# A change to a kernel

A Trainium2 kernel in Tile for eight cores. Each change is traced through the code before it is run; then its result is given, and at the end why.

## The inputs

From the reference program:

~~~python
D_MODEL = 1024
BATCH = 1
SEQ = 2048
DEPTH = 2
CHUNK = 64
N_EVEN = (DEPTH + 1) // 2
N_ODD = DEPTH // 2
A_WIDTH = D_MODEL // 2
A_HEAD_DIM = 128
A_HEADS = A_WIDTH // A_HEAD_DIM
A_SUB = 8
A_NSUB = CHUNK // A_SUB
B_WIDTH = D_MODEL // 2
B_HEAD_DIM = 64
B_HEADS = B_WIDTH // B_HEAD_DIM
B_DECAY_LORA = 64
B_ICL_LORA = 64
B_VRES_LORA = 32
C_WIDTH = D_MODEL
C_BLOCKS = 4
C_BLOCK_DIM = C_WIDTH // C_BLOCKS
C_CONV = 4
C_POW = 8.0
EVEN_SPLITS = (A_WIDTH, 2 * A_WIDTH, 3 * A_WIDTH, 4 * A_WIDTH, 4 * A_WIDTH + B_WIDTH, 4 * A_WIDTH + 2 * B_WIDTH, 4 * A_WIDTH + 3 * B_WIDTH, 4 * A_WIDTH + 4 * B_WIDTH)
EVEN_COLS = 4 * A_WIDTH + 5 * B_WIDTH
ODD_COLS = 2 * C_WIDTH
DEEPNORM_ALPHA = (2.0 * DEPTH) ** 0.25
DEEPNORM_BETA = (8.0 * DEPTH) ** -0.25
LN_EPS = 1e-5
RMS_EPS = 1e-6
B_GN_EPS = B_HEAD_DIM * 1e-5
kernel_name = 'hybrid_hgrn2_rwkv7_rglru_deepnorm_encoder'
_first_inputs = setup_float32
_narrow_inputs = setup_float32
~~~

The reference program's inputs, by name, type and shape, before any split over the cores:

~~~text
x: bfloat16 [1, 2048, 1024]
c: bfloat16 [1, 1024]
ada_w: bfloat16 [2, 1024, 3072]
ada_b: bfloat16 [2, 3072]
ln_g: bfloat16 [2, 1024]
ln_b: bfloat16 [2, 1024]
ev_w_in: bfloat16 [1, 1024, 4608]
ev_w_out: bfloat16 [1, 1024, 1024]
a_lb_logits: bfloat16 [1, 512]
a_norm_g: bfloat16 [1, 512]
b_mu: bfloat16 [1, 5, 512]
b_w0: bfloat16 [1, 512]
b_w1: bfloat16 [1, 512, 64]
b_w2: bfloat16 [1, 64, 512]
b_a0: bfloat16 [1, 512]
b_a1: bfloat16 [1, 512, 64]
b_a2: bfloat16 [1, 64, 512]
b_kk: bfloat16 [1, 512]
b_ka: bfloat16 [1, 512]
b_rk: bfloat16 [1, 8, 64]
b_gn_g: bfloat16 [1, 512]
b_gn_b: bfloat16 [1, 512]
b_vmu: bfloat16 [0, 512]
b_v0: bfloat16 [0, 512]
b_v1: bfloat16 [0, 512, 32]
b_v2: bfloat16 [0, 32, 512]
od_w_in: bfloat16 [1, 1024, 2048]
od_conv_w: bfloat16 [1, 4, 1024]
od_conv_b: bfloat16 [1, 1024]
od_wa: bfloat16 [1, 4, 256, 256]
od_ba: bfloat16 [1, 4, 256]
od_wx: bfloat16 [1, 4, 256, 256]
od_bx: bfloat16 [1, 4, 256]
od_lam: bfloat16 [1, 1024]
od_w_out: bfloat16 [1, 1024, 1024]
~~~

## The kernel

This version passes the check below. Parts that the changes do not touch are left out, as marked.

~~~python
import ml_dtypes
import numpy as np
import concourse.bass as bass
from concourse import mybir
from concourse.libnrt import PhysicalAddress, get_dma_mask_from_physical
from concourse.replica_groups import logical_to_physical_core_id
ACT = mybir.ActivationFunctionType
ALU = mybir.AluOpType
AX = mybir.AxisListType
BF = mybir.dt.bfloat16
F32 = mybir.dt.float32
U16 = mybir.dt.uint16
GROUPS = [list(range(8))]
SQRT2 = 2.0 ** 0.5
EXPM05 = float(np.exp(-0.5))
LEVELS_A = (1, 2, 4, 8, 16)
LEVELS_B = (1, 2, 4, 8, 16, 32, 64)
def input_shard_spec():
    ax = ("core_a", "core_b", "hbm")
    r = {"ada_w": (None, None, ax), "ada_b": (None, ax), "b_rk": (None, ax, None), "b_w2": (None, None, ax), "b_a2": (None, None, ax)}
    for nm in ("b_w0", "b_a0", "b_kk", "b_ka", "b_gn_g", "b_gn_b"):
        r[nm] = (None, ax)
    return r
def _constants():
# ... lines 25 to 44 left out
    cf = np.concatenate([eye, np.tile((np.arange(8) % 2)[None, :], (128, 1))], 1).astype(np.float32)
    return c16.astype(ml_dtypes.bfloat16), cu, cf
def kernel(tc, ins, outs):
    nc = tc.nc
    V, S, G, T = nc.vector, nc.scalar, nc.gpsimd, nc.tensor
    pid = nc.partition_id()
    head = pid // 2
    par = pid % 2
    c16n, cun, cfn = _constants()
    def tt(out, a, b, op=ALU.mult, e=None):
        (e or V).tensor_tensor(out=out, in0=a, in1=b, op=op)
    def ts(out, a, s1, s2=None, op0=ALU.mult, op1=ALU.add, e=None):
        if s2 is None:
            (e or V).tensor_scalar(out=out, in0=a, scalar1=s1, scalar2=None, op0=op0)
        else:
            (e or V).tensor_scalar(out=out, in0=a, scalar1=s1, scalar2=s2, op0=op0, op1=op1)
    def stt(out, a, s, b, op0=ALU.mult, op1=ALU.add):
        V.scalar_tensor_tensor(out=out, in0=a, scalar=s, in1=b, op0=op0, op1=op1)
    def act(out, a, f, bias=None, scale=None):
        kw = {}
        if bias is not None:
            kw["bias"] = bias
        if scale is not None:
            kw["scale"] = scale
        S.activation(out=out, in_=a, func=f, **kw)
    from contextlib import ExitStack
    with ExitStack() as es:
        sp = es.enter_context(tc.sbuf_pool(name="sp", bufs=1))
        CLS = [(2064, 13), (4224, 10), (8192, 4), (16384, 4)]
        CLSA = [(2048, 8), (4608, 2)]
        SHARED = ("GT", "hp", "wl", "gAt0", "gAt1", "yc", "yn", "CAH", "cxa", "tr", "sin")
        class Pool:
            def __init__(self, cls, pre):
                self.cls, self.pre = cls, pre
            def tile(self, shape, dt, name=None, tag=None):
                n = 4 if dt == F32 else 2
                for d in shape[1:]:
                    n *= d
                if name in SHARED:
                    flat = sp.tile([128, 512], BF, name=name, tag="c1024", bufs=6)
                    v = flat[0:shape[0], 0:n // 2]
                    v = v.bitcast(dt) if dt != BF else v
                    nm = "abcdef"[:len(shape) - 1]
                    return v.rearrange("p (" + " ".join(nm) + ") -> p " + " ".join(nm), **{a: d for a, d in zip(nm, shape[1:])}) if len(shape) > 2 else v
                if n <= 1024:
                    return sp.tile(list(shape), dt, name=name, **({"tag": tag} if tag else {}))
                for sz, bufs in self.cls:
                    if n <= sz:
                        flat = sp.tile([128, sz // 2], BF, name=name, tag=f"{self.pre}{sz}", bufs=bufs)
                        v = flat[0:shape[0], 0:n // 2]
                        if dt != BF:
                            v = v.bitcast(dt)
                        if len(shape) > 2:
                            nm = "abcdef"[:len(shape) - 1]
                            v = v.rearrange("p (" + " ".join(nm) + ") -> p " + " ".join(nm), **{a: d for a, d in zip(nm, shape[1:])})
                        return v
                raise ValueError((name, n))
        cp = sb = Pool(CLS, "c")
# ... lines 103 to 105 left out
        def sml(dt=F32, shape=(128, 512)):
            return pz.tile(list(shape), dt, name="sml", tag="sml")
        def smlA(dt=F32, shape=(128, 512)):
            return pa.tile(list(shape), dt, name="smlA", tag="smlA")
        def big(shape=(128, 512), f=None):
            return [(f or sml)(shape=shape) for _ in range(2)]
        def sa_(shape, dt=BF, name="t"):
            return ap_.tile(list(shape), dt, name=name)
        def st(shape, dt=BF, name="t"):
            return sb.tile(list(shape), dt, name=name)
        ld_ = nc.sync.dma_start
        la_ = nc.scalar.dma_start
        cT = cp.tile([128, 8], BF, name="cT")
        SM1 = cp.tile([14, 128], BF, name="SM1")
        cI = cp.tile([128, 128], BF, name="cI")
        ada = cp.tile([128, 2, 8, 384], BF, name="ada")
        xo = cp.tile([128, 2, 1024], BF, name="xo")
        VR = cp.tile([8, 2, 64], BF, name="VR")
# ... lines 124 to 133 left out
        wB = cp.tile([128, 8, 4, 64], BF, name="wB")
        wl = cp.tile([128, 4, 2, 64], BF, name="wl")
        wz = cp.tile([128, 8, 512], BF, name="wz")
        lo2 = cp.tile([128, 64], BF, name="lo2")
        c16 = cp.tile([128, c16n.shape[1] - 128], BF, name="c16")
        cf = cp.tile([128, cfn.shape[1]], F32, name="cf")
        cu = cp.tile([128, cun.shape[1]], U16, name="cu")
# ... lines 141 to 150 left out
        def loads_after_mod0(mo):
            V.tensor_copy(out=wB[0:1, 0, 0, 0:1], in_=mo[0:1, 0:1])
            with tc.manual_schedule(engines={mybir.EngineType.SP}):
                for q in range(4):
                    ld_(out=wB[:, :, q, :], in_=evB[q][:, :, bass.ds(pid * 64, 64)])
        ident = cI[:]
# ... lines 157 to 163 left out
        epsc = cp.tile([128, 3], F32, name="epsc")
# ... lines 165 to 167 left out
        def sqrt_warm(after):
            w = cp.tile([1, 2], F32, name="warm")
            ts(w[:, 0:1], after, 0.0, 1.0)
            act(w[:, 1:2], w[:, 0:1], ACT.Sqrt)
        psm = sml(BF, (128, 16))
        T.transpose(psm[:, 0:14], SM1[:], ident[0:14, 0:14])
        sm1 = cp.tile([128, 14], BF, name="sm1")
        V.tensor_copy(out=sm1[:], in_=psm[:, 0:14])
        adab = sm1[:, 0:6].rearrange("p (l g) -> p l g", l=2)
        muz = sm1[:, 6:14].rearrange("p (q m) -> p q m", q=2)
        cth = cp.tile([128, 8], F32, name="cth")
        cond = cp.tile([128, 8], BF, name="cond")
# ... lines 180 to 184 left out
        def mod_send(l):
# ... lines 186 to 189 left out
            mo = cp.tile([128, 4], F32, name=f"mo{l}")
# ... lines 191 to 194 left out
            me = cp.tile([128, 8, 4], F32, name=f"me{l}")
# ... lines 196 to 200 left out
        def mod_recv(l):
            md = cp.tile([128, 24], F32, name=f"md{l}")
            V.tensor_copy(out=md[:].rearrange("p (r i) -> p r i", i=3), in_=mes[l][:, :, 0:3])
            ts(md[:, 8:24], md[:, 8:24], 1.0, op0=ALU.add)
            mods[l] = md
            return md
        mod_send(0)
        md = mod_recv(0)
        hTo = cp.tile([128, 8, 2, 128], BF, name="hTo")
# ... lines 210 to 221 left out
        HH = [cp.tile([128, 2, 8, 2, 2, 128], BF, name=f"H{q}") for q in range(2)]
        H = [HH[q // 2][:, q % 2] for q in range(4)]
        hall = cp.tile([128, 8, 2, 2, 128], BF, name="hall")
        hp = st([128, 2, 2, 128], name="hp")
        wA = cp.tile([128, 8, 4, 128], BF, name="wA")
        gnb = cp.tile([128, 2, 64], BF, name="gnb")
        ang = cp.tile([128, 128], BF, name="ang")
        SM2 = cp.tile([80, 128], BF, name="SM2")
        wo = [None, None]
        lnr = cp.tile([128, 2, 2, 1024], BF, name="lnr")
        V.tensor_copy(out=lo2[0:1, 0:1], in_=hTo[0:1, 7, 0, 0:1])
# ... lines 233 to 236 left out
        PEQ = {mybir.EngineType.PE}
        ORD = tc.manual_schedule(engines={mybir.EngineType.PE, mybir.EngineType.Activation, mybir.EngineType.DVE, mybir.EngineType.Pool})
        rst = cp.tile([128, 8, 128], BF, name="rst")
        G.memset(rst[:], 1.0)
        G.memset(rst[:, :, 0:1], 0.0)
        U = [st([128, 1032], name=f"U{q}") for q in range(3)]
        for q in range(3):
            G.memset(U[q][0:64, 0:1], 0.0)
        flag = cp.tile([128, 1], F32, name="flag")
        zero8 = cp.tile([128, 8], F32, name="zero8")
        V.memset(zero8[:], 0.0)
        ORD.__enter__()
        with tc.collective(replica_groups=GROUPS, shared_outs=[h[:] for h in H] + [hall[:]], sems=5) as cc:
# ... lines 250 to 254 left out
            wl1 = cp.tile([128, 2, 4, 2, 64], BF, name="wl1")
# ... lines 256 to 283 left out
        vf = cp.tile([128, 8], F32, name="vf")
        V.tensor_copy(out=vf[:], in_=psv[:])
        V.tensor_copy(out=wA[0:1, 0, 0, 0:1], in_=hp[0:1, 0, 0, 0:1])
# ... lines 287 to 304 left out
        om = cp.tile([128, 3], F32, name="om")
        ts(om[:], vf[:, 0:3], -1.0, 1.0)
        nkk = cp.tile([128, 1], F32, name="nkk")
        ts(nkk[:], vf[:, 5:6], -1.0)
        half = cp.tile([128, 4], F32, name="half")
# ... lines 310 to 313 left out
        Y = st([128, 16, 128], name="Y")
        Q = st([128, 16, 128], name="Q")
        G.tensor_copy(out=Y[:], in_=idb)
        G.memset(Q[:], 0.0)
        DGb = ap_.tile([128, 8, 32], BF, name="DGb")
        PT = sa_([128, 8, 128], name="PT")
        G.memset(DGb[:], 0.0)
        G.memset(PT[:], 0.0)
        P = [[[sml() for n in range(2)] for c in range(2)], [[(sml, smlA)[c]() for n in range(2)] for c in range(2)]]
        def bpass(pr_, ks):
            for k in ks:
                for c in range(2):
                    for n in range(2):
                        T.matmul(P[pr_][c][n][:], lhsT=wB[:, k, 2 * pr_:2 * pr_ + 2, :].rearrange("p q n -> p (q n)"),
                                 rhs=H[k // 2][:, 4 * n:4 * n + 4, k % 2, c, :], start=(k == 0), stop=(k == 7))
# ... lines 329 to 331 left out
        def evac(q, c, n, e):
            pr_, lo = {1: (0, 0), 2: (0, 64), 0: (1, 0), 3: (1, 64)}[q]
            src = P[pr_][c][n][lo:lo + 64, :]
            dst = graw[64 * c:64 * c + 64, 512 * n:512 * n + 512] if q == 3 else U[q][64 * c:64 * c + 64, 1 + 512 * n:513 + 512 * n]
            if e is S:
                act(dst, src, ACT.Copy)
            else:
                e.tensor_copy(out=dst, in_=src)
        def halo_(q):
            V.tensor_copy(out=U[q][64:128, 0:1], in_=U[q][0:64, 1024:1025])
# ... lines 342 to 361 left out
        def lerp(q):
            tmp = st([128, 1024], name="lerp_t")
            ts(tmp[:], U[q][:, 0:1024], vf[:, q:q + 1])
            stt(rkv[q][:], U[q][:, 1:1025], om[:, q:q + 1], tmp[:])
# ... lines 366 to 390 left out
        qh = sa_([128, 8, 128], name="qh")
# ... lines 392 to 397 left out
        def qf_mm(qi):
            pps = []
            for n in range(2):
                pp = sml()
                for k in range(8):
                    T.matmul(pp[:], lhsT=wA[:, k, qi, :], rhs=H[k // 2][:, 4 * n:4 * n + 4, k % 2, bass.ds(par, 1), :].rearrange("p r c t -> p r (c t)"),
                             start=(k == 0), stop=(k == 7))
                pps.append(pp)
            return pps
# ... lines 407 to 410 left out
        V.tensor_tensor_scan(out=Bcf, data0=rst[:].rearrange("p j t -> p (j t)"), data1=ld[:], initial=0.0, op0=ALU.mult, op1=ALU.add)
        cm = cp.tile([128, 8], F32, name="cm")
        V.tensor_copy(out=cm[:], in_=Bc[:, :, 63])
        gs_ = cp.tile([128, 8], F32, name="gs_")
# ... lines 415 to 421 left out
        ecn = cp.tile([128, 8], F32, name="ecn")
        ec0 = cp.tile([128, 1], F32, name="ec0")
# ... lines 424 to 428 left out
        cvf = cp.tile([128, 10, 8], F32, name="cvf")
        hb = cp.tile([128, 2, 8], F32, name="hb")
        sp4 = cp.tile([128, 8], F32, name="sp4")
        sa = cp.tile([128, 8], F32, name="sa")
        nsp4 = cp.tile([128, 8], F32, name="nsp4")
        psc = sml(BF, (128, 80))
        T.transpose(psc[:], SM2[:], ident[0:80, 0:80])
        V.tensor_copy(out=cvf[:].rearrange("p a b -> p (a b)"), in_=psc[:])
# ... lines 437 to 440 left out
        act(sa[:], sa[:], ACT.Ln, bias=1.0)
        def vec1():
            ts(sp4[:], cvf[:, 7, :], -1.0, 0.0, op1=ALU.max)
            tt(sp4[:], sp4[:], sa[:], ALU.add)
            ts(nsp4[:], sp4[:], -4.0)
            ts(sp4[:], sp4[:], 4.0)
# ... lines 447 to 453 left out
        def g_evac(c):
            for n in range(2):
                evac(3, c, n, S)
        iA = sa_([128, 8, 128], name="iA")
        gA = sa_([128, 8, 128], name="gA")
        def ig_mm(rh):
            pi = sml(shape=(128, 2, 2, 128))
            for r in range(2):
                for k in range(8):
                    T.matmul(pi[:, r].rearrange("p q n -> p (q n)"), lhsT=H[k // 2][:, 2 * rh + r, k % 2, bass.ds(par, 1), :].rearrange("p c t -> p (c t)"),
                             rhs=wA[:, k, 2:4, :].rearrange("p q n -> p (q n)"), start=(k == 0), stop=(k == 7))
            rl = slice(2 * rh, 2 * rh + 2)
            act(iA[:, rl], pi[:, :, 0, :], ACT.Copy)
            act(gA[:, rl], pi[:, :, 1, :], ACT.Copy)
        nicl = st([128, 1024], name="nicl")
        ts(nicl[:], tha[:], -0.5, -0.5)
        AR = st([128, 8, 2, 128], name="AR")
        Bt = st([128, 8, 128], name="Bt")
        Kt = st([128, 8, 128], name="Kt")
        def jt(t):
            return t[:].rearrange("p (j t) -> p j t", j=8)
# ... lines 475 to 479 left out
        SC = st([128, 2, 8, 4, 128], name="SC")
        SCf = SC[:].rearrange("p c j q t -> p (c j) q t")
        strict, incl = mask4[:, 0:1, :].broadcast_to([128, 4, 128]), mask4[:, 1:2, :].broadcast_to([128, 4, 128])
        def score_mm(ty, g):
            ps = sml(shape=(128, 4, 128))
            for i in range(4):
                j, pr = 4 * (g % 2) + i, slice(64 * (g // 2), 64 * (g // 2) + 64)
                T.matmul(ps[:, i, :], lhsT=(Bt, Kt)[ty // 2][pr, j, :], rhs=AR[pr, j, ty % 2, :], start=True, stop=True)
            return ps
        def score(ty, gs=range(4)):
            for g in gs:
                gl = slice(4 * g, 4 * g + 4)
                ps = score_mm(ty, g)
                if ty == 3:
                    tt(SCf[:, gl, ty, :], ps[:], incl)
                    continue
                act(SCf[:, gl, ty, :], ps[:], ACT.Copy)
                tt(SCf[:, gl, ty, :], SCf[:, gl, ty, :], incl if ty % 2 else strict, e=G)
        def halves(t, m, odd):
            return t.rearrange("p (b two m) -> p b two m", two=2, m=m)[:, :, odd, :]
        def halves4(t, m, odd):
            return t.rearrange("p g (b two m) -> p g b two m", two=2, m=m)[:, :, :, odd, :]
        X = st([128, 16, 128], name="X")
        kfac = st([128, 1024], name="kfac")
        kh = st([128, 1024], name="kh")
        ts(kfac[:], tha[:], half[:, 2:3], half[:, 3:4])
        tt(kh[:], kB[:], kfac[:])
        pns = [score_mm(0, g) for g in range(4)]
        ig_mm(0)
        for g in range(4):
            gl = slice(4 * g, 4 * g + 4)
            tt(SCf[:, gl, 0, :], pns[g][:], strict)
            V.copy_predicated(out=halves4(Y[:, gl], 1, 1), mask=halves(mB[0], 1, 1).unsqueeze(1).broadcast_to([128, 4, 64, 1]), data=halves4(SCf[:, gl, 0, :], 1, 1))
            px = sml(BF, (128, 4, 128))
            for i in range(4):
                T.transpose(px[:, i, :], Y[:, 4 * g + i, :], ident)
            act(X[:, gl], px[:], ACT.Copy)
        def k_side():
            tt(Kt[:], jt(kh), jt(E2))
        def r_lerp():
            halo_(0)
            lerp(0)
        def r_side():
            tt(AR[:, :, 1, :], jt(rB), jt(E1))
            V.tensor_copy(out=gs_[:], in_=Bc[:, :, 127])
            tt(gs_[:, 0:7], gs_[:, 0:7], cm[:, 1:8], ALU.add)
            act(gs_[:], gs_[:], ACT.Exp)
            act(ec0[:], cm[:, 0:1], ACT.Exp)
        bon = st([128, 1024], name="bon")
        RW = st([128, 2, 8, 2, 64], name="RW")
        TBK = st([128, 8, 2, 2, 64], name="TBK")
        bs = cp.tile([128, 8, 2], F32, name="bs")
        VG = st([128, 8, 2, 2, 64], name="VG")
        gvt = st([128, 8, 2, 64], name="gvt")
        gAt = sa_([128, 8, 128], name="gAt")
        def vg_major(n):
            pt = sml(BF, (128, 4, 2, 128))
            for j in range(4):
                tl = slice(128 * (4 * n + j), 128 * (4 * n + j) + 128)
                T.transpose(pt[:, j, 0, :], vB[:, tl], ident)
                T.transpose(pt[:, j, 1, :], graw[:, tl], ident)
            act(VG[:, 4 * n:4 * n + 4].rearrange("p j q c n -> p j q (c n)"), pt[:], ACT.Copy)
        def token_major(*j4s):
            for j4 in j4s:
                pt = sml(BF, (128, 2, 3, 128))
                for jj in range(2):
                    j = 2 * j4 + jj
                    T.transpose(pt[:, jj, 0, :], AR[:, j, 0, :], ident)
                    T.transpose(pt[:, jj, 1, :], Bt[:, j, :], ident)
                    T.transpose(pt[:, jj, 2, :], Kt[:, j, :], ident)
                V.tensor_copy(out=RW[:, :, 2 * j4:2 * j4 + 2, 0, :], in_=pt[:, :, 0, :].rearrange("p j (c n) -> p c j n", c=2))
                act(TBK[:, 2 * j4:2 * j4 + 2].rearrange("p j q c n -> p j q (c n)"), pt[:, :, 1:3, :], ACT.Copy)
        def bonus():
            stt(bon[:], rB[:], vf[:, 7:8], kh[:], op0=ALU.mult, op1=ALU.mult)
            pbn = sml(shape=(128, 8, 2))
            for j in range(8):
                T.matmul(pbn[:, j, :], lhsT=bon[:, 128 * j:128 * j + 128], rhs=bd2, start=True, stop=True)
            V.tensor_copy(out=bs[:], in_=pbn[:])
        lst = {"D": fA[:], "poff": None}
        def a_prep():
            ts(khf, fA[:], -0.5, 0.5)
            ts(fA[:], fA[:], 0.5, 0.5)
            tt(qhf, q0f, fA[:])
        def dscore(kk_, qq_):
            pd = smlA(shape=(128, 8, 32))
            for r in range(8):
                for b in range(4):
                    T.matmul(pd[32 * b:32 * b + 32, r, :], lhsT=kk_[:, r, 32 * b:32 * b + 32], rhs=qq_[:, r, 32 * b:32 * b + 32], start=True, stop=True)
            return pd
        def dpred(pd, mask):
            V.copy_predicated(out=DGb[:], mask=mask.unsqueeze(1).broadcast_to([128, 8, 32]), data=pd[:])
        def a_level(li):
            m = (1, 2, 4, 8, 16, 32, 64)[li]
            D = lst["D"]
            nb = 1024 // (2 * m)
            if m <= 16:
                lst.setdefault("q", []).append((dscore(khA, qh), mA[li + 1]))
            else:
                if lst["poff"] is None:
                    lst["poff"] = big((128, 4, 128), smlA)
                poff = lst["poff"]
                for r in range(8):
                    for b in range(128 // (2 * m)):
                        o = 2 * m * b
                        T.matmul(poff[r // 4][o:o + m, r % 4, o + m:o + 2 * m], lhsT=khA[:, r, o:o + m], rhs=qh[:, r, o + m:o + 2 * m], start=True, stop=True)
            Dv = D.rearrange("p (n two) -> p n two", two=2)
            q4 = qhf.rearrange("p (n two m) -> p n two m", two=2, m=m)
            k4 = khf.rearrange("p (n two m) -> p n two m", two=2, m=m)
            tt(q4[:, :, 1, :], q4[:, :, 1, :], Dv[:, :, 0:1].broadcast_to([128, nb, m]))
            tt(k4[:, :, 0, :], k4[:, :, 0, :], Dv[:, :, 1:2].broadcast_to([128, nb, m]), e=G)
            Dn = ap_.tile([128, nb], F32, name=f"Dn{m}")
            tt(Dn[:], Dv[:, :, 0], Dv[:, :, 1], e=G)
            lst["D"] = Dn[:]
        def mv_(*cs):
            for c in cs:
                pv = sml(shape=(128, 8, 64))
                for j in range(8):
                    T.matmul(pv[:, j, :], lhsT=SC[:, c, j, 2, :], rhs=VG[:, j, 0, c, :], start=True, stop=True)
                act(RW[:, c, :, 1, :], pv[:], ACT.Copy)
        def flag_():
            V.tensor_copy(out=flag[:], in_=cf[:, bass.ds(pid + 128, 1)])
        def gate_tanh():
            act(gvt[:], VG[:, :, 1].rearrange("p j c n -> p j (c n)").rearrange("p j (c n) -> p j c n", c=2), ACT.Tanh, scale=0.5)
            act(gAt[:], gA[:], ACT.Tanh, scale=0.5)
        GBt = [None, None]
        def gbt(l):
            gb = big()
            for k in range(8):
                T.matmul(gb[k // 4][:, 128 * (k % 4):128 * (k % 4) + 128], lhsT=mods[l][:, 16 + k:17 + k].broadcast_to([128, 128]), rhs=identf, start=True, stop=True)
            GBt[l] = st([128, 1024], name=f"GBt{l}")
            for n in range(2):
                act(GBt[l][:, 512 * n:512 * n + 512], gb[n][:], ACT.Copy, scale=0.5 / SQRT2)
        P1 = st([128, 2, 8, 64], name="P1")
        P2 = st([128, 2, 8, 64], name="P2")
        def gnw(i):
            return gnb[:, i, :].unsqueeze(1).unsqueeze(1).broadcast_to([128, 2, 8, 64])
        def gn_prep():
            gt_ = gvt[:].rearrange("p j c n -> p c j n")
            tt(P2[:], VG[:, :, 0].rearrange("p j c n -> p c j n"), bs[:].rearrange("p j c -> p c j").unsqueeze(3).broadcast_to([128, 2, 8, 64]), e=G)
            tt(P2[:], P2[:], gnw(1), ALU.add, e=G)
            tt(P1[:], gnw(0), gt_, e=G)
            tt(P2[:], P2[:], gt_, e=G)
        def ga_prep():
            tt(gA[:], gAt[:], ang[:].unsqueeze(1).broadcast_to([128, 8, 128]), e=G)
        def gate_mul():
            stt(gvt[:], gvt[:], 1.0, VG[:, :, 1], op0=ALU.add, op1=ALU.mult)
            stt(gAt[:], gAt[:], 1.0, gA[:], op0=ALU.add, op1=ALU.mult)
        def wo_scale(l, ks, e):
            for k in ks:
                tt(wo[l][:, k, :], wo[l][:, k, :], GBt[l][:], e=e)
        def diag0():
            lst["q"] = [(dscore(khA, q0), mA[0])]
        def apred():
            for x in lst["q"]:
                dpred(*x)
            lst["q"] = []
        def L(f, *a):
            return lambda: f(*a)
        def wo0_load():
            wo[0] = cp.tile([128, 8, 1024], BF, name="wo0")
            ld_(out=wo[0][:], in_=ins["ev_w_out"][0].rearrange("(k p) n -> p k n", p=128))
        Sall = st([128, 8, 64], name="Sall")
        G.memset(Sall[0:64, 0, :], 0.0)
        SL = sa_([128, 9, 128], F32, name="SL")
        G.memset(SL[:, 0, :], 0.0)
        KT = sa_([128, 8, 128], name="KT")
        def a_state():
            poff = lst["poff"]
            for h in range(2):
                rl = slice(4 * h, 4 * h + 4)
                act(PT[0:64, rl, 64:128], poff[h][0:64, :, 64:128], ACT.Copy)
                act(PT[0:32, rl, 32:64], poff[h][0:32, :, 32:64], ACT.Copy)
                act(PT[64:96, rl, 96:128], poff[h][64:96, :, 96:128], ACT.Copy)
            pk = sml(BF, (128, 8, 128))
            for r in range(8):
                T.transpose(pk[:, r, :], khA[:, r, :], ident)
            act(KT[:], pk[:], ACT.Copy)
        SLOT = {
            (1, 0): [L(ig_mm, 2), L(g_evac, 0)],
            (1, 1): [L(g_evac, 1)],
            (1, 2): [L(a_prep), L(k_side), L(mod_send, 1), wo0_load],
            (2, 0): [L(diag0), L(a_level, 0), L(ig_mm, 3)],
            (2, 1): [L(token_major, 0)],
            (2, 2): [L(apred), L(r_lerp)],
            (3, 0): [L(token_major, 1), L(a_level, 1)],
            (3, 1): [L(token_major, 2)],
            (3, 2): [L(apred), L(a_level, 2), L(r_side), L(vg_major, 0)],
            (4, 0): [L(token_major, 3), L(score, 2, (0, 1)), L(a_level, 3)],
            (4, 1): [L(score, 2, (2, 3)), L(gbt, 0)],
            (4, 2): [L(vg_major, 1), L(apred), L(a_level, 4), L(bonus), L(vec1), L(mod_recv, 1)],
            (5, 0): [L(score, 1, (0, 1)), L(apred), L(a_level, 5)],
            (5, 1): [L(score, 1, (2, 3))],
            (5, 2): [L(a_level, 6), flag_, L(mv_, 0, 1), L(gate_tanh), gate_mul],
            (6, 0): [L(score, 3, (0, 1)), gn_prep, ga_prep],
            (6, 1): [L(score, 3, (2, 3))],
            (6, 2): [],
        }
        ig_mm(1)
        for lv in range(1, 7):
            m = LEVELS_B[lv]
            def half(f, engs):
                for h in range(2):
                    p_ = sml(shape=(128, 8, 64 // m_, m_))
                    for i in range(8):
                        f(p_, 8 * h + i, i)
                    engs(slice(8 * h, 8 * h + 8), p_, h)
            m_ = m
            def copy_to(t):
                def go(gl, p_, h):
                    if h:
                        V.tensor_copy(out=halves4(t[:, gl], m_, 0), in_=p_[:])
                    else:
                        act(halves4(t[:, gl], m_, 0), p_[:], ACT.Copy)
                return go
            def pred(gl, p_, h):
                V.copy_predicated(out=halves4(Y[:, gl], m, 1), mask=halves(mB[lv], m, 1).unsqueeze(1).broadcast_to([128, 8, 64 // m, m]), data=p_[:])
            half(lambda p_, g, i: T.matmul(p_[:, i], lhsT=SCf[:, g, 0, :], rhs=halves(X[:, g, :], m, 0), start=True, stop=True), copy_to(Q))
            for f in SLOT[lv, 0]:
                f()
            half(lambda p_, g, i: T.matmul(p_[:, i], lhsT=Q[:, g, :], rhs=halves(Y[:, g, :], m, 1), start=True, stop=True), pred)
            for f in SLOT[lv, 1]:
                f()
            if lv < 6:
                m_ = 2 * m
                half(lambda p_, g, i: T.matmul(p_[:, i], lhsT=Y[:, g, :], rhs=halves(ident, m_, 0), start=True, stop=True), copy_to(X))
            for f in SLOT[lv, 2]:
                f()
        WZ = st([128, 16, 2, 64], name="WZ")
        RWf = RW[:].rearrange("p c j q n -> p (c j) (q n)")
        for g in range(4):
            pw = sml(shape=(128, 4, 128))
            for i in range(4):
                T.matmul(pw[:, i, :], lhsT=Y[:, 4 * g + i, :], rhs=RWf[:, 4 * g + i, :], start=True, stop=True)
            if g % 2:
                V.tensor_copy(out=WZ[:, 4 * g:4 * g + 4].rearrange("p j q n -> p j (q n)"), in_=pw[:])
            else:
                act(WZ[:, 4 * g:4 * g + 4].rearrange("p j q n -> p j (q n)"), pw[:], ACT.Copy)
        a_state()
        D = lst["D"]
        GT = st([128, 8, 64], name="GT")
        GH = st([128, 8, 64], F32, name="GH")
        pg = sml(shape=(128, 8, 64))
        for j in range(8):
            for c in range(2):
                T.matmul(pg[64 * c:64 * c + 64, j, :], lhsT=WZ[:, 8 * c + j, 0, :], rhs=TBK[:, j, 0, c, :], start=True, stop=True)
        tt(GT[:], pg[:], eye64.unsqueeze(1).broadcast_to([128, 8, 64]), ALU.add)
        ph = sml(shape=(128, 8, 64))
        for j in range(8):
            for c in range(2):
                T.matmul(ph[64 * c:64 * c + 64, j, :], lhsT=TBK[:, j, 0, c, :], rhs=WZ[:, 8 * c + j, 1, :], start=True, stop=False)
                T.matmul(ph[64 * c:64 * c + 64, j, :], lhsT=TBK[:, j, 1, c, :], rhs=VG[:, j, 0, c, :], start=False, stop=True)
        tt(GH[:], ph[:], gs_[:].unsqueeze(2).broadcast_to([128, 8, 64]))
        Rh = st([128, 8, 128], name="Rh")
        for jh in range(2):
            pr_ = sml(shape=(128, 4, 128))
            for j in range(4):
                for c in range(2):
                    jj = 4 * jh + j
                    T.matmul(pr_[64 * c:64 * c + 64, j, :], lhsT=WZ[:, 8 * c + jj, 0, :], rhs=SC[:, c, jj, 1, :], start=True, stop=True)
            tt(Rh[:, 4 * jh:4 * jh + 4, :], pr_[:], AR[:, 4 * jh:4 * jh + 4, 1, :], ALU.add)
        pds = big((128, 4, 128), smlA)
        for r in range(8):
            T.matmul(pds[r // 4][:, r % 4, :], lhsT=KT[:, r, :], rhs=iA[:, r, :], start=True, stop=True)
        cD = cp.tile([128, 9], F32, name="cD")
        sfin = sa_([128, 128], name="sfin")
        sall = sa_([128, 8, 128], name="sall")
        sin = sa_([128, 128], F32, name="sin")
        STt = sa_([128, 8, 128], name="STt")
        def sl_step(r):
            stt(SL[:, r + 1, :], SL[:, r, :], D[:, r:r + 1], pds[r // 4][:, r % 4, :])
        def sl_end():
            V.tensor_copy(out=sfin[:], in_=SL[:, 8, :])
        def cd_scan():
            V.tensor_tensor_scan(out=cD[:, 1:9], data0=D, data1=zero8[:], initial=flag[:], op0=ALU.mult, op1=ALU.add)
        def pt_diag(b):
            bl = slice(32 * b, 32 * b + 32)
            V.tensor_copy(out=PT[bl, :, bl], in_=DGb[bl])
        def st_step(r):
            stt(STt[:, r, :], sin[:], cD[:, r:r + 1], SL[:, r, :])
        def sin_():
            V.tensor_copy(out=sin[:], in_=sall[:, bass.ds(head * 2, 1), :].rearrange("p r n -> p (r n)"))
        DW = st([128, 8, 4, 128], name="DW")
        def dw(m):
            for kk in range(4):
                act(DW[:, m, kk, :], ident, ACT.Copy, scale=cvf[:, kk, m:m + 1])
        T0 = st([64, 64], name="T0")
        SBb = cp.tile([128, 8, 2, 64], BF, name="SBb")
        SBa = cp.tile([128, 8, 128], BF, name="SBa")
        pys = [None, None]
        def gn_ops(c):
            py = pys[c]
            Ysq = st([128, 8, 64], F32, name="Ysq")
            s1 = cp.tile([128, 8], F32, name=f"s1{c}")
            s2 = cp.tile([128, 8], F32, name=f"s2{c}")
            m2 = cp.tile([128, 8], F32, name=f"m2{c}")
            yn = sb.tile([128, 8, 64], BF, name="yn", tag="yn")
            eng = G if c == 0 else V
            def norm(js):
                for j in js:
                    act(yn[:, j, :], py[:, j, :], ACT.Identity, scale=s2[:, j:j + 1], bias=m2[:, j:j + 1])
            return [
                lambda: act(Ysq[:], py[:], ACT.Square),
                lambda: V.tensor_reduce(out=s1[:], in_=py[:], axis=AX.X, op=ALU.add),
                lambda: (ts(s1[:], s1[:], 1.0 / 64), tt(m2[:], s1[:], s1[:]), V.tensor_reduce(out=s2[:], in_=Ysq[:], axis=AX.X, op=ALU.add)),
                lambda: (stt(s2[:], s2[:], 1.0 / 64, m2[:], op1=ALU.subtract), act(s2[:], s2[:], ACT.Sqrt, bias=epsc[:, 0:1])),
                lambda: (V.reciprocal(out=s2[:], in_=s2[:]), stt(m2[:], s1[:], -1.0, s2[:], op1=ALU.mult), norm(range(8))),
                lambda: tt(yn[:], yn[:], P1[:, c], e=eng),
                lambda: tt(SBb[:, :, c, :], yn[:], P2[:, c], ALU.add, e=eng),
            ]
        sqrt_warm(cvf[0:1, 0, 0:1])
        FILL = {0: [[L(sl_step, r), L(dw, r)] for r in range(8)], 1: []}
        V.tensor_copy(out=cD[:, 0:1], in_=flag[:])
        for c in range(2):
            py = pys[c] = sml(shape=(128, 8, 64))
            pr = slice(64 * c, 64 * c + 64)
            if c == 1:
                g0 = gn_ops(0)
                g0[0]()
                FILL[1] = [[cd_scan, L(pt_diag, 0), L(pt_diag, 1), L(pt_diag, 2), L(pt_diag, 3)], [g0[1]], [g0[2]], [g0[3], sin_], [g0[4]] + [L(st_step, r) for r in range(3)], [L(st_step, r) for r in range(3, 6)], [L(st_step, r) for r in range(6, 8)], [g0[5], g0[6]]]
            for j in range(8):
                if not (c == 1 and j == 7):
                    pst = sml(shape=(128, 64))
                    T.matmul(pst[pr, :], lhsT=GT[pr, j, :], rhs=Sall[pr, j, :], start=True, stop=True)
                T.matmul(py[:, j, :], lhsT=SC[:, c, j, 1, :], rhs=WZ[:, 8 * c + j, 1, :], start=True, stop=False)
                T.matmul(py[:, j, :], lhsT=SC[:, c, j, 3, :], rhs=VG[:, j, 0, c, :], start=False, stop=False)
                T.matmul(py[:, j, :], lhsT=Rh[pr, j, :], rhs=Sall[pr, j, :], start=False, stop=True)
                if c == 1 and j == 7:
                    pass
                elif j < 7:
                    stt(Sall[pr, j + 1, :], pst[pr, :], gs_[pr, j:j + 1], GH[pr, j, :])
                else:
                    stt(T0[:], pst[pr, :], gs_[pr, j:j + 1], GH[pr, j, :])
                    psh = sml(shape=(128, 64))
                    T.matmul(psh[64:128, :], lhsT=eye64[0:64, :], rhs=T0[:], start=True, stop=True)
                    ts(Sall[64:128, 0, :], psh[64:128, :], ec0[64:128, :])
                for f in FILL[c][j]:
                    f()
            if c == 0:
                sl_end()
                with tc.collective(replica_groups=GROUPS, shared_outs=[sall[:]], sems=1) as cc:
                    inc = cc.remote_dma_broadcast_einops(sall[:], sfin[:], remote_sem=cc.sems[0], repeat="R p f -> S p R f")
                    cc.wait_inc(cc.sems[0], inc, acquire=[sall[:]])
                wo_scale(0, range(8), G)
        po = big((128, 4, 128), smlA)
        for r in range(8):
            T.matmul(po[r // 4][:, r % 4, :], lhsT=PT[:, r, :], rhs=iA[:, r, :], start=True, stop=False)
            T.matmul(po[r // 4][:, r % 4, :], lhsT=qh[:, r, :], rhs=STt[:, r, :], start=False, stop=True)
        g1 = gn_ops(1)
        g1[0]()
        g1[1]()
        osq = sa_([128, 8, 128], F32, name="osq")
        for n in range(2):
            act(osq[:, 4 * n:4 * n + 4], po[n][:], ACT.Square)
        g1[2]()
        g1[3]()
        os_ = cp.tile([128, 8], F32, name="os_")
        g1[4]()
        V.tensor_reduce(out=os_[:], in_=osq[:], axis=AX.X, op=ALU.add)
        act(os_[:], os_[:], ACT.Sqrt, scale=1.0 / 128, bias=epsc[:, 1:2])
        V.reciprocal(out=os_[:], in_=os_[:])
        on = sa_([128, 8, 128], name="on")
        for f in g1[5:]:
            f()
        for n in range(2):
            tt(on[:, 4 * n:4 * n + 4], po[n][:], os_[:, 4 * n:4 * n + 4].unsqueeze(2).broadcast_to([128, 4, 128]))
        tt(SBa[:], on[:], gA[:])
        ORD.__exit__(None, None, None)
        RCa = cp.tile([128, 8, 128], BF, name="RCa")
        RCb = cp.tile([128, 2, 8, 64], BF, name="RCb")
        with tc.collective(replica_groups=GROUPS, shared_outs=[RCa[:], RCb[:]], sems=2) as cc:
            incb = cc.remote_dma_broadcast_einops(RCb[:], SBb[:], remote_sem=cc.sems[0], rearrange="R p S c f -> S p c R f")
            inca = cc.remote_dma_broadcast_einops(RCa[:], SBa[:], remote_sem=cc.sems[1], rearrange="R p S f -> S p R f")
            cc.wait_inc(cc.sems[0], incb, acquire=[RCb[:]])
            cc.wait_inc(cc.sems[1], inca, acquire=[RCa[:]])
        cv = cvf
        gbt(1)
        w1 = []
        for i in range(2):
            w = cp.tile([128, 8, 1024], BF, name=f"w1{i}")
            nc.sync.dma_start(out=w[:], in_=ins["od_w_in"][0].rearrange("(k p) n -> p k n", p=128)[:, :, 1024 * i:1024 * i + 1024])
            w1.append(w)
        wo[1] = cp.tile([128, 8, 1024], BF, name="wo1")
        nc.sync.dma_start(out=wo[1][:], in_=ins["od_w_out"][0].rearrange("(k p) n -> p k n", p=128))
        wg = cp.tile([128, 2, 8, 256], BF, name="wg")
        for i, nm in enumerate(("od_wa", "od_wx")):
            nc.sync.dma_start(out=wg[:, i], in_=ins[nm][0].rearrange("g (m p) n -> p (g m) n", p=128))
        wo_scale(1, range(8), G)
        def outproj_start(xin, late, warm):
            py = [big() for _ in range(2)]
            pw = sml()
            for c in range(2):
                for n in range(2):
                    T.matmul(py[c][n][:], lhsT=ident, rhs=xin[:, c, 512 * n:512 * n + 512], start=True, stop=False)
            for i in range(warm):
                T.matmul(pw[:], lhsT=ident, rhs=late, start=True, stop=True)
            return py
        def outproj(py, mix, l, korder, each=None):
            for k in korder:
                if each is not None:
                    each(k)
                for c in range(2):
                    for n in range(2):
                        T.matmul(py[c][n][:], lhsT=mix(k, c), rhs=wo[l][:, k, 512 * n:512 * n + 512], start=False, stop=(k == korder[-1]))
            return py
        def lnorm(py, l, xn, done=None):
            st6 = sb.tile([128, 2, 2, 6], F32, name="st6", tag="st6")
            mv = sb.tile([128, 2, 3], F32, name="mv", tag="mv")
            for c in range(2):
# ... lines 888 to 890 left out
                act(mv[:, c, 1:2], mv[:, c, 1:2], ACT.Sqrt, bias=epsc[:, 2:3])
                V.reciprocal(out=mv[:, c, 1:2], in_=mv[:, c, 1:2])
                stt(mv[:, c, 2:3], mv[:, c, 0:1], -1.0, mv[:, c, 1:2], op0=ALU.mult, op1=ALU.mult)
                act(xn[:, c, 0:512], py[c][0][:], ACT.Identity, scale=mv[:, c, 1:2], bias=mv[:, c, 2:3])
                ts(xn[:, c, 512:1024], py[c][1][:], mv[:, c, 0:1], mv[:, c, 1:2], op0=ALU.subtract, op1=ALU.mult)
                if done is not None:
                    done(c)
        mixT = st([128, 8, 2, 128], name="mixT")
        PEO = tc.manual_schedule(engines=PEQ)
        PEO.__enter__()
        py0 = outproj_start(xo, xo[:, 0, 0:512], 12)
        for kh_ in (1, 0):
            pt = sml(BF, (128, 4, 2, 128))
            for kk in range(4):
                for c in range(2):
                    if kh_ == 0:
                        src = RCa[:, 2 * kk + c, :]
                        T.transpose(pt[:, kk, c, :], src, ident)
                    else:
                        src = RCb[:, c, 2 * kk:2 * kk + 2, :].rearrange("p r f -> p (r f)")
                        T.transpose(pt[:, kk, c, :], src, ident)
            V.tensor_copy(out=mixT[:, 4 * kh_:4 * kh_ + 4, 0], in_=pt[:, :, 0])
            act(mixT[:, 4 * kh_:4 * kh_ + 4, 1], pt[:, :, 1], ACT.Copy)
        xn0 = st([128, 2, 1024], name="xn0")
        sqrt_warm(mixT[0:1, 7, 1, 0:1])
        lnorm(outproj(py0, lambda k, c: mixT[:, k, c, :], 0, (4, 5, 6, 7, 0, 1, 2, 3)), 0, xn0)
        PEO.__exit__(None, None, None)
        a1 = cp.tile([128, 2, 8], F32, name="a1")
# ... lines 919 to 923 left out
        for kh_ in range(2):
            pt = sml(BF, (128, 4, 2, 128))
            for kk in range(4):
                for c in range(2):
                    T.transpose(pt[:, kk, c, :], xn0[:, c, 128 * (4 * kh_ + kk):128 * (4 * kh_ + kk) + 128], ident)
            for kk in range(4):
                k = 4 * kh_ + kk
                if kk % 2:
                    act(h1[:, k], pt[:, kk], ACT.Identity, scale=a1[:, 0, k:k + 1], bias=a1[:, 1, k:k + 1])
                else:
                    ts(h1[:, k], pt[:, kk], a1[:, 0, k:k + 1], a1[:, 1, k:k + 1])
        tail = st([128, 8, 2, 3], name="tail")
        V.tensor_copy(out=tail[:], in_=h1[:, :, :, 125:128])
# ... lines 937 to 940 left out
        HL = st([128, 17, 8, 3], name="HL")
# ... lines 942 to 945 left out
        for c in range(2):
            V.tensor_copy(out=hh[:, :, c, :], in_=HL[:, bass.ds(pid + 8 * c, 1)].rearrange("p r m f -> p (r m) f"))
        x1 = st([128, 2, 1024], name="x1")
        tt(x1[:], xn0[:], lnr[:, 0, 0, :].unsqueeze(1).broadcast_to([128, 2, 1024]), e=G)
        tt(x1[:], x1[:], lnr[:, 0, 1, :].unsqueeze(1).broadcast_to([128, 2, 1024]), ALU.add, e=G)
        XC = st([128, 8, 2, 132], name="XC")
        xcb = st([128, 8, 256], name="xcb")
        g1t = st([128, 8, 256], name="g1t")
        sg = st([128, 8, 256], name="sg")
        av = [sa_([128, 2, 256], F32, name=f"av{g}") for g in range(4)]
        Tt = [sa_([128, 2, 256], F32, name=f"Tt{g}") for g in range(4)]
        hs = st([128, 8, 256], F32, name="hs")
        a2 = hs
        gx = st([128, 8, 256], name="gx")
        ssum = cp.tile([128, 8, 2], F32, name="ssum")
        Z = st([128, 8, 256], name="Z")
# ... lines 962 to 964 left out
        def proj(m0):
            pt = sml(shape=(128, 2, 256))
            for mm in range(2):
                m = m0 + mm
                for k in range(8):
                    T.matmul(pt[:, mm, :], lhsT=w1[m // 8][:, k, 128 * (m % 8):128 * (m % 8) + 128], rhs=h1[:, k], start=(k == 0), stop=(k == 7))
            return pt
        def xproj(g):
            pt = proj(2 * g)
            act(XC[:, 2 * g:2 * g + 2, :, 3:131], pt[:].rearrange("p m (c t) -> p m c t", c=2), ACT.Copy)
        def halo(g):
            ph = smlA(shape=(128, 2, 2, 3))
            for m in (2 * g, 2 * g + 1):
                for k in range(8):
                    T.matmul(ph[:, m % 2], lhsT=w1[0][:, k, 128 * m:128 * m + 128], rhs=hh[:, k], start=(k == 0), stop=(k == 7))
            V.tensor_copy(out=XC[:, 2 * g:2 * g + 2, :, 0:3], in_=ph[:])
        def gates(g):
            gl = slice(2 * g, 2 * g + 2)
            pc = sml(shape=(128, 2, 2, 128))
            for m_ in range(2):
                m = 2 * g + m_
                for kk in range(4):
                    T.matmul(pc[:, m_], lhsT=DW[:, m, kk, :], rhs=XC[:, m, :, kk:kk + 128], start=(kk == 0), stop=(kk == 3))
            for m_ in range(2):
                m = 2 * g + m_
                ts(xcb[:, m, :], pc[:, m_].rearrange("p c t -> p (c t)"), cvf[:, 4, m:m + 1], op0=ALU.add)
            thg = [st([128, 2, 256], F32, name=f"thg{i}") for i in range(2)]
            for i in range(2):
# ... lines 993 to 996 left out
                for mo in range(2):
                    m = 2 * g + mo
                    act(thg[i][:, mo, :], pgt[:, mo, :], ACT.Tanh, scale=0.5, bias=hb[:, i, m:m + 1])
                    if i == 0:
                        act(av[g][:, mo, :], thg[0][:, mo, :], ACT.Exp, scale=nsp4[:, m:m + 1], bias=nsp4[:, m:m + 1])
                        act(Tt[g][:, mo, :], thg[0][:, mo, :], ACT.Tanh, scale=sp4[:, m:m + 1], bias=sp4[:, m:m + 1])
            tt(a2[:, gl], av[g][:], av[g][:], e=G)
            V.tensor_reduce(out=ssum[:, gl], in_=thg[0][:].rearrange("p m (c t) -> p m c t", c=2), axis=AX.X, op=ALU.add)
            stt(Tt[g][:], a2[:, gl], 1.0, Tt[g][:], op0=ALU.add, op1=ALU.mult)
            stt(gx[:, gl], thg[1][:], 1.0, xcb[:, gl], op0=ALU.add, op1=ALU.mult)
            av4 = av[g][:].rearrange("p m (c t) -> p m c t", c=2)
            V.tensor_copy(out=Z4[:, gl, :, 0], in_=av4[:, :, :, 0])
# ... lines 1009 to 1011 left out
        def scan(out, g, d1):
            V.tensor_tensor_scan(out=out.rearrange("p m t -> p (m t)"), data0=av[g][:].rearrange("p m t -> p (m t)"),
                                 data1=d1.rearrange("p m t -> p (m t)"), initial=0.0, op0=ALU.mult, op1=ALU.add)
        def gproj(g):
            pt = proj(8 + 2 * g)
            ml = slice(2 * g, 2 * g + 2)
            act(g1t[:, ml], pt[:], ACT.Tanh, scale=0.5)
            stt(sg[:, ml], g1t[:, ml], 1.0, pt[:], op0=ALU.add, op1=ALU.mult)
            tt(Ac[:, ml], Ac[:, ml], sg[:, ml], e=G)
# ... lines 1021 to 1037 left out
        cxo = cp.tile([128, 8, 2, 2], F32, name="cxo")
# ... lines 1039 to 1046 left out
        V.tensor_copy(out=cxo[:, :, :, 1], in_=h4[:, :, :, 127])
        cxa = cp.tile([128, 8, 32], F32, name="cxa")
# ... lines 1049 to 1056 left out
        CAH = cp.tile([128, 2, 8, 2, 8], F32, name="CAH")
# ... lines 1058 to 1061 left out
        PHs = cp.tile([128, 8, 17], F32, name="PHs")
        V.memset(PHs[:, :, 0:1], 0.0)
        PHo = cp.tile([128, 8, 16], F32, name="PHo")
        V.tensor_tensor_scan(out=PHo[:].rearrange("p m s -> p (m s)"), data0=CAH[:, 0].rearrange("p m c r -> p (m c r)"),
                             data1=CAH[:, 1].rearrange("p m c r -> p (m c r)"), initial=0.0, op0=ALU.mult, op1=ALU.add)
        V.tensor_copy(out=PHs[:, :, 1:17], in_=PHo[:])
        hin = cp.tile([128, 8, 2], F32, name="hin")
# ... lines 1069 to 1072 left out
        def gated(k):
            for c in range(2):
                stt(mix1[:, k, c, :], Ac4[:, k, c, :], hin[:, k, c:c + 1], mix1[:, k, c, :])
        xn1 = st([128, 2, 1024], name="xn1")
        outproj(py1, lambda k, c: mix1[:, k, c, :], 1, range(8), gated)
        OA = [cp.tile([128, 7, 1024], BF, name=f"OA{c}") for c in range(2)]
        od = outs[0][0].rearrange("(c r p) d -> p c r d", c=2, p=128)
        def done(c):
            tt(xn1[:, c, :], xn1[:, c, :], lnr[:, 1, 0, :])
            tt(xn1[:, c, :], xn1[:, c, :], lnr[:, 1, 1, :], ALU.add)
        lnorm(py1, 1, xn1, done)
        SRC = ((1, 2, 3), (4, 5), (6, 7))
# ... lines 1085 to 1106 left out
~~~

## The check

Each version is built for the chip and then run in the instruction-level simulator with its race detector on. The run must end, and the outputs must be finite and agree with the reference within bounds. A version can fail by a data race, a semaphore race, a deadlock, NaN or inf, wrong values, a read of memory that it has not written, or a refusal by the build. The simulator fills memory that was never written with NaN and refuses most reads of bytes that still belong to an earlier tile. Tile gives a tile its slot at its first write; tiles of one tag take their slots in the order in which the code first writes them, while other ready work may be reordered; a deadlock over slots is found when the kernel is built.

## Change 1, to the kernel above

~~~diff
--- before.py
+++ after.py
@@ -657,20 +657,20 @@
         SLOT = {
             (1, 0): [L(ig_mm, 2), L(g_evac, 0)],
             (1, 1): [L(g_evac, 1)],
-            (1, 2): [L(a_prep), L(k_side), L(mod_send, 1), wo0_load],
+            (1, 2): [L(a_prep), L(k_side), L(mod_send, 1), wo0_load, L(gbt, 0)],
             (2, 0): [L(diag0), L(a_level, 0), L(ig_mm, 3)],
             (2, 1): [L(token_major, 0)],
             (2, 2): [L(apred), L(r_lerp)],
             (3, 0): [L(token_major, 1), L(a_level, 1)],
             (3, 1): [L(token_major, 2)],
-            (3, 2): [L(apred), L(a_level, 2), L(r_side), L(vg_major, 0)],
-            (4, 0): [L(token_major, 3), L(score, 2, (0, 1)), L(a_level, 3)],
-            (4, 1): [L(score, 2, (2, 3)), L(gbt, 0)],
-            (4, 2): [L(vg_major, 1), L(apred), L(a_level, 4), L(bonus), L(vec1), L(mod_recv, 1)],
-            (5, 0): [L(score, 1, (0, 1)), L(apred), L(a_level, 5)],
+            (3, 2): [L(apred), L(a_level, 2), L(r_side), L(vg_major, 0), L(wo_scale, 0, (0, 1), G)],
+            (4, 0): [L(token_major, 3), L(score, 2, (0, 1)), L(a_level, 3), L(wo_scale, 0, (2,), G)],
+            (4, 1): [L(score, 2, (2, 3))],
+            (4, 2): [L(vg_major, 1), L(apred), L(a_level, 4), L(wo_scale, 0, (3,), G), L(bonus), L(vec1), L(mod_recv, 1)],
+            (5, 0): [L(score, 1, (0, 1)), L(apred), L(a_level, 5), L(wo_scale, 0, (4,), G)],
             (5, 1): [L(score, 1, (2, 3))],
             (5, 2): [L(a_level, 6), flag_, L(mv_, 0, 1), L(gate_tanh), gate_mul],
-            (6, 0): [L(score, 3, (0, 1)), gn_prep, ga_prep],
+            (6, 0): [L(score, 3, (0, 1)), gn_prep, ga_prep, L(wo_scale, 0, (5, 6, 7), G)],
             (6, 1): [L(score, 3, (2, 3))],
             (6, 2): [],
         }
@@ -755,13 +755,16 @@
             bl = slice(32 * b, 32 * b + 32)
             V.tensor_copy(out=PT[bl, :, bl], in_=DGb[bl])
         def st_step(r):
-            stt(STt[:, r, :], sin[:], cD[:, r:r + 1], SL[:, r, :])
+            G.scalar_tensor_tensor(out=STt[:, r, :], in0=sin[:], scalar=cD[:, r:r + 1], in1=SL[:, r, :], op0=ALU.mult, op1=ALU.add)
         def sin_():
-            V.tensor_copy(out=sin[:], in_=sall[:, bass.ds(head * 2, 1), :].rearrange("p r n -> p (r n)"))
+            G.tensor_copy(out=sin[:], in_=sall[:, bass.ds(head * 2, 1), :].rearrange("p r n -> p (r n)"))
         DW = st([128, 8, 4, 128], name="DW")
         def dw(m):
             for kk in range(4):
-                act(DW[:, m, kk, :], ident, ACT.Copy, scale=cvf[:, kk, m:m + 1])
+                if m < 6:
+                    act(DW[:, m, kk, :], ident, ACT.Copy, scale=cvf[:, kk, m:m + 1])
+                else:
+                    ts(DW[:, m, kk, :], ident, cvf[:, kk, m:m + 1])
         T0 = st([64, 64], name="T0")
         SBb = cp.tile([128, 8, 2, 64], BF, name="SBb")
         SBa = cp.tile([128, 8, 128], BF, name="SBa")
@@ -782,12 +785,13 @@
                 lambda: V.tensor_reduce(out=s1[:], in_=py[:], axis=AX.X, op=ALU.add),
                 lambda: (ts(s1[:], s1[:], 1.0 / 64), tt(m2[:], s1[:], s1[:]), V.tensor_reduce(out=s2[:], in_=Ysq[:], axis=AX.X, op=ALU.add)),
                 lambda: (stt(s2[:], s2[:], 1.0 / 64, m2[:], op1=ALU.subtract), act(s2[:], s2[:], ACT.Sqrt, bias=epsc[:, 0:1])),
-                lambda: (V.reciprocal(out=s2[:], in_=s2[:]), stt(m2[:], s1[:], -1.0, s2[:], op1=ALU.mult), norm(range(8))),
+                lambda n=8: (V.reciprocal(out=s2[:], in_=s2[:]), stt(m2[:], s1[:], -1.0, s2[:], op1=ALU.mult), norm(range(n))),
                 lambda: tt(yn[:], yn[:], P1[:, c], e=eng),
                 lambda: tt(SBb[:, :, c, :], yn[:], P2[:, c], ALU.add, e=eng),
+                norm,
             ]
         sqrt_warm(cvf[0:1, 0, 0:1])
-        FILL = {0: [[L(sl_step, r), L(dw, r)] for r in range(8)], 1: []}
+        FILL = {0: [[L(sl_step, r)] + ([L(dw, r // 2)] if r % 2 == 0 and r < 6 else []) for r in range(8)], 1: []}
         V.tensor_copy(out=cD[:, 0:1], in_=flag[:])
         for c in range(2):
             py = pys[c] = sml(shape=(128, 8, 64))
@@ -795,7 +799,7 @@
             if c == 1:
                 g0 = gn_ops(0)
                 g0[0]()
-                FILL[1] = [[cd_scan, L(pt_diag, 0), L(pt_diag, 1), L(pt_diag, 2), L(pt_diag, 3)], [g0[1]], [g0[2]], [g0[3], sin_], [g0[4]] + [L(st_step, r) for r in range(3)], [L(st_step, r) for r in range(3, 6)], [L(st_step, r) for r in range(6, 8)], [g0[5], g0[6]]]
+                FILL[1] = [[g0[1]], [cd_scan] + [L(pt_diag, b) for b in range(4)] + [sin_] + [L(st_step, r) for r in range(8)], [g0[2]], [g0[3]], [g0[4]], [], [], [g0[5], g0[6]]]
             for j in range(8):
                 if not (c == 1 and j == 7):
                     pst = sml(shape=(128, 64))
@@ -819,7 +823,6 @@
                 with tc.collective(replica_groups=GROUPS, shared_outs=[sall[:]], sems=1) as cc:
                     inc = cc.remote_dma_broadcast_einops(sall[:], sfin[:], remote_sem=cc.sems[0], repeat="R p f -> S p R f")
                     cc.wait_inc(cc.sems[0], inc, acquire=[sall[:]])
-                wo_scale(0, range(8), G)
         po = big((128, 4, 128), smlA)
         for r in range(8):
             T.matmul(po[r // 4][:, r % 4, :], lhsT=PT[:, r, :], rhs=iA[:, r, :], start=True, stop=False)
@@ -828,21 +831,24 @@
         g1[0]()
         g1[1]()
         osq = sa_([128, 8, 128], F32, name="osq")
+        os_ = cp.tile([128, 8], F32, name="os_")
+        on = sa_([128, 8, 128], name="on")
         for n in range(2):
             act(osq[:, 4 * n:4 * n + 4], po[n][:], ACT.Square)
         g1[2]()
         g1[3]()
-        os_ = cp.tile([128, 8], F32, name="os_")
-        g1[4]()
+        g1[4](4)
         V.tensor_reduce(out=os_[:], in_=osq[:], axis=AX.X, op=ALU.add)
         act(os_[:], os_[:], ACT.Sqrt, scale=1.0 / 128, bias=epsc[:, 1:2])
         V.reciprocal(out=os_[:], in_=os_[:])
-        on = sa_([128, 8, 128], name="on")
-        for f in g1[5:]:
-            f()
         for n in range(2):
             tt(on[:, 4 * n:4 * n + 4], po[n][:], os_[:, 4 * n:4 * n + 4].unsqueeze(2).broadcast_to([128, 4, 128]))
+        g1[7](range(4, 8))
+        g1[5]()
+        g1[6]()
         tt(SBa[:], on[:], gA[:])
+        for m in (3, 4, 5, 6, 7):
+            dw(m)
         ORD.__exit__(None, None, None)
         RCa = cp.tile([128, 8, 128], BF, name="RCa")
         RCb = cp.tile([128, 2, 8, 64], BF, name="RCb")
~~~

### Trace

1. Hunks, in order.
 - SLOT table: `L(gbt, 0)` moves from (4,1) to the end of (1,2). `wo_scale(0, …, G)` is split over (3,2), (4,0), (4,2), (5,0) and (6,0). Touched: two `sml` PSUM tiles, `GBt0` (tag c2064, 13 slots), `wo0` (tag c16384, 4 slots), the Pool queue.
 - `st_step` becomes `G.scalar_tensor_tensor` and `sin_` becomes `G.tensor_copy`. Touched: `STt`, `sin`, `cD`, `SL`, `sall`.
 - `dw(m)`: ScalarE for m<6, VectorE for m=6,7. Touched: `DW`, `cvf`.
 - `gn_ops`: entry 4 takes `n=8`, and an entry 7, `norm`, is appended.
 - FILL[0] runs `dw(r // 2)` for r=0,2,4. FILL[1] is re-dealt.
 - The old `wo_scale(0, range(8), G)` after the collective is removed.
 - Tail: `os_` and `on` tile() calls move up; `norm` is split 4+4; `dw` runs for 3..7.

2. `gbt(0)` at (1,2): are its inputs written? It reads `mods[l][:, 16 + k:17 + k]`, set by `md = mod_recv(0)` long before the loop, and `identf`, whose definition is in omitted lines, though the setup section comes before the loop. It writes `gb[k // 4]`, columns 128*(k%4): k=0..3 in tile 0, k=4..7 in tile 1, 512 fp32 each, one bank per tile. `act(GBt[l][:, 512 * n:512 * n + 512], …)` empties both. Every byte is written before `wo_scale` reads it.

3. Can the two extra `sml` tiles at (1,2) starve PE, which is in program order under ORD? The older long-lived `sml` tiles are `P[1][0][n]`, read by `g_evac(0)` at (1,0); `P[1][1]` is in `smlA`, read at (1,1). `pi` in `ig_mm` and each `half` tile are emptied in their own call, ahead of the next allocation. So no earlier holder waits for anything after `gbt`. The ScalarE copies that free `gb` follow directly. `mod_send` is partly left out; nothing printed shows a PSUM tile of it outliving the call. The old place, (4,1), also sat between two `half` calls. This closes on `act(GBt[l]…, gb[n][:], …)`.

4. Does `GBt0`, born earlier, overfill tag c2064? It now lives from (1,2) to (6,0). Visible users of that class around (2,2): `c16`, `graw`, `vB`, `U0` (until `lerp(0)`), `rB`, `lerp_t`, `E1` (until `r_side`), `Bt`, `Kt`, `kh`, `GBt0`: eleven, if the tiles defined in omitted lines have the usual [128,1024] bf16 size. `E2`'s last printed use is `k_side` at (1,2); `kfac` and `nicl` have no printed reader in the loop. At (4,2): `c16`, `graw`, `vB`, `rB`, `Bt`, `Kt`, `kh`, `bon`, `GBt0`: nine. At (6,0): `c16`, `gvt`, `P1`, `P2`, `Kt`, `GBt0`. After (6,0) the tile dies earlier than before, so `GH`, `Rh` and `Ysq` have more room. The margin is about two of 13; a fully exact total needs the omitted lines. No overflow is shown.

5. Is `wo[0]` there at its first scaling? `wo0_load` runs in (1,2); `L(wo_scale, 0, (0, 1), G)` is traced in (3,2), so the list entry is not None. Slots of c16384: `ada` (12288 B), `HH` two (16384 B each), `SC` (16384 B) fill four. `wo0` needs one back; `ada`'s last printed purpose is the modulation, and `L(mod_send, 1)` stands before `wo0_load`. If instead an `HH` slot is the one used, `ig_mm(3)` on PE at (2,0) frees it, and PE does not wait for the (3,2) Pool work. The load is on the SP queue and Tile makes Pool wait for its semaphore. Pool may stall, but what frees the slot is earlier in order.

6. Coverage of the scaling: (0,1), (2), (3), (4), (5,6,7) gives k=0..7, each once. The removed call carried no wait of its own. `outproj(…, 0, …)` reads `wo[0]` much later, after all eight writes. Neighbours on Pool: the `a_level` multiplies at (3,2) and (4,0) come before it, and `gn_prep`, `ga_prep` before the last three. Those touch other tiles.

7. Is `G.scalar_tensor_tensor` legal with these operands? Out `STt[:, r, :]` bf16, `sin[:]` fp32, `cD[:, r:r + 1]` fp32 [128,1], `SL[:, r, :]` fp32: all SBUF, all 128 partitions from partition 0. The Trainium skill's PSUM page says GpSimd cannot touch PSUM; none of these is PSUM (`pds` is consumed by `sl_step`, still on V). The skill does not say whether Pool takes this opcode with a pointer scalar. Shapes and memories hold; the opcode remains an unproven point, with no printed refusal.

8. `sin_` on Pool: `bass.ds(head * 2, 1)` is a bass expression of `pid`, used already by SP (`pid * 64`), PE (`par`) and DVE. `head*2` is at most 6, inside 8. The read of `sall` follows `cc.wait_inc(…, acquire=[sall[:]])`, in the traced c==0 block, so the dependency goes to whichever engine reads. Each Pool core then reads only its own partitions of `sin`, and Tile adds the wait from `sin_` to `st_step` in any case.

9. FILL[1], by hand. j=0: `g0[1]` reduces py into s1. j=1: `cd_scan` on V writes cD[:,1:9]; column 0 was written before the loop; four `pt_diag`; then Pool copies `sin` and runs `st_step` r=0..7, reading cD 0..7 and SL 0..7. Middle, j=3: `g0[3]` makes s2. j=4: `g0[4]()` uses n=8, all eight j of `yn`. j=7: `g0[5]` and `g0[6]` on Pool, behind the eight steps. Could Pool waiting for peers' `sall` block what those peers need? `sfin` is sent by every core after c==0, before any Pool `sin_`; the order is the same on all cores. No cycle.

10. Shared tag c1024 (6 slots): `sin` first written at j=1, `yn` of c=0 at j=4. Formerly j=3 then j=4, so the sequence is the same. `STt` still comes after `sall` in a2048.

11. The tail. `g1[4](4)` makes s2, m2 and yn[0:4]; `g1[7](range(4, 8))` makes yn[4:8]; only then `g1[5]()` reads all of yn. `on` is written from `po` after `os_` is reciprocated; its tile() move does not matter, as the slot comes at first write, still after `osq` (a different tag, a4608). ScalarE order: norm 0..3, Sqrt of `os_`, norm 4..7. V order: reduce, reciprocal, two `tt`, `g1[5]`, `g1[6]`, SBa. Each wait points backward.

12. `DW` coverage: r=0,2,4 gives 0,1,2, and the tail gives 3..7: all eight before `gates` reads `DW[:, m, kk, :]`. For m=6,7 `ts(…, ident, cvf[:, kk, m:m + 1])` is one bf16 tensor times an fp32 [128,1] scalar: the same product as Copy with that scale. Both operands start at partition 0.

13. Weighing. No certain fault appears: every read has its earlier writer, and every tile's coverage is complete. The riskiest new access is `G.scalar_tensor_tensor`, closed as to memory by all operands being SBUF tiles but not by any statement about the opcode; next is `GBt0`'s longer life in c2064, where visible users leave room. The forecast is a pass, with a build refusal as the leading alternative and a slot deadlock after it.

Verdict before the run: it passes the check (chance of passing: 77 in 100).

### Result

The version was refused by the build.

~~~text
ValueError: I-1830: Engine Pool is invalid for TensorScalarPtr instruction. Must be DVE. A scalar_tensor_tensor runs only on the Vector engine (DVE), and the compiler refuses the program. Use nc.vector.scalar_tensor_tensor
~~~

## Trying a fix

The message says that a scalar_tensor_tensor, named TensorScalarPtr there, must run on DVE and is invalid on Pool. The only printed call on Pool is in `st_step`, which the change turned from `stt` into `G.scalar_tensor_tensor`; step 7 left that opcode open. The operands' memory and shapes are not at issue. Other printed Pool work uses `tensor_tensor`, `tensor_copy` or `memset`. The repair has to supply `sin * cD + SL` while leaving this work on Pool. Two `tensor_tensor` instructions do it, with the column of `cD` broadcast over 128 elements. `a_level` already runs that form on Pool: an in-place bf16 output, with a broadcast fp32 second input. Returning to `stt` would also build, but would give up the move off DVE.

~~~diff
--- before.py
+++ after.py
@@ -756,5 +756,6 @@
             V.tensor_copy(out=PT[bl, :, bl], in_=DGb[bl])
         def st_step(r):
-            G.scalar_tensor_tensor(out=STt[:, r, :], in0=sin[:], scalar=cD[:, r:r + 1], in1=SL[:, r, :], op0=ALU.mult, op1=ALU.add)
+            tt(STt[:, r, :], sin[:], cD[:, r:r + 1].broadcast_to([128, 128]), e=G)
+            tt(STt[:, r, :], STt[:, r, :], SL[:, r, :], ALU.add, e=G)
         def sin_():
             G.tensor_copy(out=sin[:], in_=sall[:, bass.ds(head * 2, 1), :].rearrange("p r n -> p (r n)"))
~~~

The refused opcode is gone, and both replacements read and write only SBUF. No tile is added, and `STt` still has its first write after `sin_`. The product is now rounded to bf16 before the addition, one extra rounding per element, which should stay within bounds because the result was bf16 already. The main remaining risk is a slot deadlock from the earlier `GBt0` or `wo0` scaling, which the build refusal could have hidden. Chance of passing: 82 in 100.

The patched version passed the check.

The run confirms that the two Pool `tensor_tensor` instructions build and that the rest of the change passes with them; on a chip the patched version was not run. The patch cures the fault for the check and keeps the work on Pool. It gives up the single fused instruction: sixteen instead of eight, with the product rounded to bf16. The bf16 output claimed for `a_level` rests on left-out lines that define `khf`, and its second input is printed as fp32, in `Dn`, only after the first level. The in-place write there is also not shared by the first replacement, which reads `sin` and writes `STt`.

## Why change 1 failed

The rule that decides the case comes from the message: a `scalar_tensor_tensor` belongs to the Vector engine, whatever the memories and shapes of its operands. Before the change `st_step` went through the helper `stt`, which is fixed to `V.scalar_tensor_tensor`, so these lines could not reach Pool.

On a chip. The build refuses this version, so no program exists and nothing reaches a chip.

The trace in hindsight. Step 7 went wrong. It checked that all operands were SBUF tiles on 128 partitions, left the engine's acceptance of the opcode open and closed with "no printed refusal". The printed code held a hint: of the helpers `tt`, `ts` and `stt`, only `stt` has no `e` argument, and the printed Pool arithmetic before the change all goes through `tt`. That is a hint, not proof; the rule itself stands in the message.

Step 13 named the right line as the riskiest access and a build refusal as the leading alternative, yet forecast a pass.

The patched version keeps the Pool copy of step 8, the new order of step 9 and the earlier scaling of steps 4 and 5. It passed with them together, so the slot deadlock held as a further risk did not occur.

To carry over. When an edit moves an instruction to another engine, check that this engine accepts that very operation before checking operands and order; a `scalar_tensor_tensor` belongs on the Vector engine, and a helper without an engine argument is a sign to look.
